# A change to a kernel

A Trainium2 kernel in Tile for eight cores. Each change is traced through the code before it is run; then its result is given, and at the end why.

## The inputs

From the reference program:

~~~python
D_MODEL = 1024
BATCH = 1
SEQ = 256
DEPTH = 2
N_HEADS = 16
HEAD_DIM = D_MODEL // N_HEADS
ROPE_THETA = 10000.0
NORM_EPS = 1e-6
PLE_DIM = 256
N_MIXERS = 2
N_MOBA_LAYERS = (DEPTH + 1) // 2
N_NSA_LAYERS = DEPTH // 2
NEG_INF = -1e30
FORCE_SCORE = 1e30
MOBA_BLOCK = 256
MOBA_TOPK = 3
MOBA_Q_CHUNK = 16
MOBA_IN = 4 * D_MODEL
NSA_KV_GROUPS = 4
NSA_HEADS_PER_GROUP = N_HEADS // NSA_KV_GROUPS
NSA_KV_DIM = NSA_KV_GROUPS * HEAD_DIM
NSA_N_BRANCH = 3
CMP_LEN = 32
CMP_STRIDE = 16
CMP_HIDDEN = 4 * HEAD_DIM
SEL_BLOCK = 64
SEL_TOPN = 16
WINDOW = 512
NSA_Q_CHUNK = 64
NSA_IN = D_MODEL + 2 * NSA_N_BRANCH * NSA_KV_DIM + NSA_N_BRANCH * N_HEADS + D_MODEL
kernel_name = "hybrid_moba_nsa_gated_ple_trunk"
_drawn_inputs = setup_float32
def setup_float32(seed: int = 0) -> dict:
    key = jax.random.key(0)
    ks = jax.random.split(key, 17)
    f32 = jnp.float32
    def nrm(k, shape, scale):
        return jax.random.normal(k, shape, f32) * scale
    def gain(k, shape):
        return 1.0 + 0.01 * jax.random.normal(k, shape, f32)
    return {
        "x": nrm(ks[0], (BATCH, SEQ, D_MODEL), 1.0),
        "p": nrm(ks[1], (DEPTH, BATCH, SEQ, PLE_DIM), 1.0),
        "norm_gain": gain(ks[2], (DEPTH, D_MODEL)),
        "moba_w_in": nrm(ks[3], (N_MOBA_LAYERS, D_MODEL, MOBA_IN), D_MODEL ** -0.5),
        "moba_q_gain": gain(ks[4], (N_MOBA_LAYERS, HEAD_DIM)),
        "moba_k_gain": gain(ks[5], (N_MOBA_LAYERS, HEAD_DIM)),
        "moba_w_out": nrm(ks[6], (N_MOBA_LAYERS, D_MODEL, D_MODEL), D_MODEL ** -0.5),
        "nsa_w_in": nrm(ks[7], (N_NSA_LAYERS, D_MODEL, NSA_IN), D_MODEL ** -0.5),
        "nsa_q_gain": gain(ks[8], (N_NSA_LAYERS, HEAD_DIM)),
        "nsa_k_gain": gain(ks[9], (N_NSA_LAYERS, NSA_N_BRANCH, HEAD_DIM)),
        "nsa_cmp_pe": nrm(ks[10], (N_NSA_LAYERS, 2, CMP_LEN, HEAD_DIM), 0.1),
        "nsa_cmp_w1": nrm(ks[11], (N_NSA_LAYERS, 2, CMP_LEN * HEAD_DIM, CMP_HIDDEN), (CMP_LEN * HEAD_DIM) ** -0.5),
        "nsa_cmp_w2": nrm(ks[12], (N_NSA_LAYERS, 2, CMP_HIDDEN, HEAD_DIM), CMP_HIDDEN ** -0.5),
        "nsa_w_out": nrm(ks[13], (N_NSA_LAYERS, D_MODEL, D_MODEL), D_MODEL ** -0.5),
        "ple_w_proj": nrm(ks[14], (DEPTH, PLE_DIM, D_MODEL), PLE_DIM ** -0.5),
        "ple_gate_gain": gain(ks[15], (DEPTH, D_MODEL)),
        "ple_w_gate": nrm(ks[16], (DEPTH, D_MODEL, D_MODEL), D_MODEL ** -0.5),
    }
def setup_float32(seed=0):
    import zlib
    import numpy as np
    out = dict(_drawn_inputs(seed))
    spreads = {}
    factors = {'norm_gain': 8.0,
     'moba_q_gain': 8.0,
     'moba_k_gain': 8.0,
     'nsa_q_gain': 8.0,
     'nsa_k_gain': 8.0,
     'nsa_cmp_pe': 3.937,
     'ple_gate_gain': 8.0}
    for name, (base, spread) in spreads.items():
        noise = np.random.default_rng([zlib.crc32(name.encode()), seed]).standard_normal(out[name].shape)
        drawn = base * np.exp(spread * noise) if base else spread * noise
        out[name] = __import__('jax').numpy.asarray(drawn.astype(out[name].dtype))
    for name, factor in factors.items():
        out[name] = (out[name] * factor).astype(out[name].dtype)
    return out
def setup_inputs():
    return {k: jnp.asarray(v).astype(jnp.bfloat16) for k, v in setup_float32(0).items()}
~~~

## The kernel

This version passes the check below. Parts that the changes do not touch are left out, as marked.

~~~python
import einops
import numpy as np
import ml_dtypes
import concourse.bass as bass
from concourse import mybir
BF = mybir.dt.bfloat16
F16 = mybir.dt.float16
F32 = mybir.dt.float32
ALU = mybir.AluOpType
ACTF = mybir.ActivationFunctionType
AX = mybir.AxisListType
ENG = mybir.EngineType
GROUP = [list(range(8))]
EPS = 1e-6
NEG = -1e30
SIG_MIN = -40.0
def input_shard_spec():
    return {}
def _constants():
    half = 32
    inv = 10000.0 ** (-np.arange(half, dtype=np.float32) / half)
    def tab(pos):
        a = pos.astype(np.float32)[:, None] * inv
        c, s = np.cos(a), np.sin(a)
        return np.concatenate([c, c], 1), np.concatenate([-s, s], 1)
# ... lines 26 to 32 left out
    ropec = np.stack([np.tile(cc.T, (2, 1)), np.tile(cs.T, (2, 1))], 1)
    ident = np.eye(128, dtype=np.float32)
# ... lines 35 to 42 left out
class View:
    def __init__(self, buf, idx, chain):
        self.buf, self.idx, self.chain = buf, idx, chain
    def _next(self, idx, step):
        return View(self.buf, idx, self.chain + (step,))
    def __getitem__(self, key):
        k = key if isinstance(key, tuple) else (key,)
        first = k[0]
        rows = self.idx.shape[0]
        a = 0 if first.start is None else first.start // 32
        b = rows if first.stop is None else -(-first.stop // 32)
        return self._next(self.idx[(slice(a, b),) + k[1:]], ("get", key))
    def rearrange(self, pattern, **sizes):
        return self._next(einops.rearrange(self.idx, pattern, **sizes), ("rearrange", pattern, sizes))
    def unsqueeze(self, axis):
        return self._next(np.expand_dims(self.idx, axis), ("unsqueeze", axis))
    def to_broadcast(self, shape):
        full = (self.idx.shape[0],) + tuple(shape[1:])
        return self._next(np.broadcast_to(self.idx, full), ("to_broadcast", shape))
    def bitcast(self, dtype):
        return self._next(self.idx, ("bitcast", dtype))
    def resolve(self):
        ap = self.buf.real()
        for step in self.chain:
            if step[0] == "get":
                ap = ap[step[1]]
            elif step[0] == "rearrange":
                ap = ap.rearrange(step[1], **step[2])
            elif step[0] == "bitcast":
                ap = ap.bitcast(step[1])
            elif step[0] == "unsqueeze":
                ap = ap.unsqueeze(step[1])
            else:
                ap = ap.to_broadcast(step[1])
        return ap
    @property
    def width(self):
        return int(np.prod(self.idx.shape[1:]))
class Buf:
    def __init__(self, plan, shape, dtype, name, psum):
        self.plan, self.shape, self.dtype, self.name, self.psum = plan, shape, dtype, name, psum
        rows = -(-shape[0] // 32)
        self.idx = np.arange(rows * int(np.prod(shape[1:]))).reshape([rows] + list(shape[1:]))
        self.size = self.idx.size
        self.tile, self.bank, self.left = None, None, 0
        self.hist = []
    def __getitem__(self, key):
        return View(self, self.idx, ())[key]
    def real(self):
        if self.tile is None:
            pool = self.plan.psum_pool if self.psum else self.plan.sbuf_pool
            self.plan.n_tiles += 1
            kw = {"tag": f"bank{self.bank}"} if self.psum else {}
            self.tile = pool.tile(self.shape, self.dtype, name=f"{self.name}_{self.plan.n_tiles}", **kw)
        return self.tile
class Op:
    __slots__ = ("eng", "emit", "dur", "deps", "succ", "prio", "start", "end", "views", "dma", "idx", "gated", "name", "gate", "ndep", "extra", "alts", "bias")
FILL = 0.8
SKEW = 2.0
HOP = {"PE": 0.2, "ACT": 0.15, "DVE": 0.15, "POOL": 0.15, "SP": 0.0}
class Plan:
    def __init__(self, nc, sbuf_pool, psum_pool, banks):
        self.nc, self.sbuf_pool, self.psum_pool, self.banks = nc, sbuf_pool, psum_pool, banks
        self.ops, self.bufs, self.n_tiles = [], [], 0
        self.bias = 0.0
    def buf(self, shape, dtype, name, psum=False):
        b = Buf(self, list(shape), dtype, name, psum)
        self.bufs.append(b)
        return b
    def add(self, eng, emit, dur, writes, reads, dma=0.0, gated=True, name="", after=()):
        op = Op()
        op.eng, op.emit, op.dur, op.dma, op.gated, op.name = eng, emit, dur, dma, gated, name
        op.idx, op.succ, op.deps, op.gate, op.extra = len(self.ops), [], {}, None, 0.0
        op.views = []
        op.alts = [(eng, emit, dur)]
        op.bias = self.bias
        for a in after:
            op.deps[a.idx] = True
        for vs, w in ((writes, True), (reads, False)):
            for v in vs:
                b = v.buf
                op.views.append((b, w))
                if b.psum:
                    mask = np.unique(v.idx // (b.size // b.idx.shape[0]))
                    key = np.zeros(4, bool)
                    key[mask] = True
                else:
                    key = np.zeros(b.size, bool)
                    key[v.idx.ravel()] = True
                keep = []
                for o, ow, ok in b.hist:
                    if o is op:
                        keep.append((o, ow, ok))
                        continue
                    if (w or ow) and (ok & key).any():
                        raw = ow and not w
                        op.deps[o.idx] = op.deps.get(o.idx, False) or raw
                        if w and not (ok & ~key).any():
                            continue
                    keep.append((o, ow, ok))
                keep.append((op, w, key))
                b.hist = keep
        self.ops.append(op)
        return op
    def lag(self, a, b):
        if a.dma:
            return 0.35 if a.eng == "POOL" and not a.name.startswith("load") else 2.0 if a.gated else 1.0
        if a.eng == b.eng:
            return 0.1 if a.eng in ("ACT", "DVE", "POOL") and b.deps[a.idx] else 0.0
        return HOP[a.eng]
    def issue(self, nc, fill, pw):
        pe = 0.5
        last = {"DVE": 0.0, "POOL": 0.0}
        for op in self.plan_order():
            if op.eng == "PE":
                for _ in range(int((op.start - pe) * FILL / (0.125 if pe > 3.0 else 0.25))):
                    nc.tensor.matmul(fill[:], lhsT=pw[:, 0:128].resolve(), rhs=pw[:, 0:256].resolve(), start=True, stop=True)
                pe = op.end
            if op.gate is not None:
                (nc.vector if last["DVE"] > last["POOL"] else nc.gpsimd).memset(op.gate.resolve(), 0.0)
            if op.eng in last:
                last[op.eng] = op.start
            op.emit()
    def plan_order(self):
        best, reserve = None, []
        for _ in range(4):
            order = self.schedule(reserve)
            end = max(o.end for o in order)
            if best is None or end < best[0]:
                best = (end, [(o, o.start, o.end, o.eng, o.emit, [(b, b.bank) for b, _ in o.views if b.psum]) for o in order])
            reserve = sorted((o.start + 0.45, o.start + 0.45 + o.dma) for o in order if o.eng == "POOL" and o.dma and not o.name.startswith("load"))
        for o, o.start, o.end, o.eng, o.emit, banks in best[1]:
            for b, b.bank in banks:
                pass
        return [x[0] for x in best[1]]
    def schedule(self, reserve):
        ops = self.ops
        for b in self.bufs:
            b.bank, b.left = None, 0
        for op in ops:
            op.succ = []
            op.eng, op.emit, op.dur = op.alts[0]
        for op in ops:
            for d in op.deps:
                ops[d].succ.append(op)
            op.ndep = len(op.deps)
            for b in {id(b): b for b, _ in op.views if b.psum}.values():
                b.left += 1
        for op in reversed(ops):
            op.prio = op.dur + op.dma + max((self.lag(op, s) + s.prio for s in op.succ), default=0.0) + op.extra
        ready = [op for op in ops if op.ndep == 0]
        free = {}
# ... lines 195 to 199 left out
        def ready_at(op):
            return max((ops[d].end + self.lag(ops[d], op) for d in op.deps), default=0.0)
        for op in ready:
            rt[op.idx] = ready_at(op)
        while ready:
            hold = {}
            for op in ready:
                if len(op.alts) > 1:
                    op.eng, op.emit, op.dur = min(op.alts, key=lambda a: max(rt[op.idx], free.get(a[0], 0.0)) + a[2])
                t = max(rt[op.idx], free.get(op.eng, 0.0))
                need = [b for b, _ in op.views if b.psum and b.bank is None]
                if need:
                    if not banks:
                        continue
                    t = max(t, min(bank_free[k] for k in banks) + 0.2)
                if op.dma and op.eng == "SP" and op.gated:
                    t = max(t, dma_free - (1.3 if t < 17.0 else 0.8))
                    for r0, r1 in reserve:
                        d0 = max(t + 0.96, dma_free)
                        if d0 < r1 and d0 + op.dma > r0 + 0.1:
                            t = max(t, r1 - 0.96)
                hold.setdefault(op.eng, []).append((t, -op.prio - op.bias, op))
            pick = None
            for eng, lst in hold.items():
                t0 = min(x[0] for x in lst)
                cand = min((x for x in lst if x[0] <= t0 + 0.03), key=lambda x: x[1])
                better = [x for x in lst if x[0] < cand[0] + cand[2].dur * 0.7 and x[1] < cand[1] - 1.0]
                if better:
                    cand = min(better, key=lambda x: x[1])
                if pick is None or cand[0] < pick[0]:
                    pick = cand
            assert pick is not None, "no PSUM bank left"
            t, _, op = pick
            for b, _ in op.views:
                if b.psum and b.bank is None:
                    k = min(banks, key=lambda k: bank_free[k])
                    banks.remove(k)
                    b.bank = k
            op.start = t
            free[op.eng] = t + op.dur
            op.end = t + op.dur
            if op.dma:
                d0 = max(t + op.dur + (0.35 if op.eng == "POOL" else 0.9), dma_free)
                dma_free = d0 + op.dma
                op.end = dma_free
            for b in {id(b): b for b, _ in op.views if b.psum}.values():
                b.left -= 1
                if b.left == 0:
                    banks.append(b.bank)
                    bank_free[b.bank] = op.end
            order.append(op)
            ready.remove(op)
            for s in op.succ:
                s.ndep -= 1
                if s.ndep == 0:
                    rt[s.idx] = ready_at(s)
                    ready.append(s)
        order.sort(key=lambda o: (o.start, o.idx))
        return order
def width(args, kw):
    for k in ("in_", "in0"):
        v = kw.get(k)
        if isinstance(v, View):
            return v.width
    return kw["out"].width if "out" in kw else args[0].width
class Engine:
    def __init__(self, plan, name, real, cost):
        self.plan, self.name, self.real, self.cost = plan, name, real, cost
    def prepare(self, method, args, kw):
        writes, reads = [], []
        for i, a in enumerate(args):
# ... lines 271 to 276 left out
        def res(a):
            return a.resolve() if isinstance(a, View) else a
        def emit():
            return fn(*[res(a) for a in args], **{k: res(a) for k, a in kw.items()})
        return emit, self.cost(method, args, kw), writes, reads
    def __getattr__(self, method):
        def call(*args, **kw):
            emit, cost, writes, reads = self.prepare(method, args, kw)
            return self.plan.add(self.name, emit, cost, writes, reads, name=f"{method}:{writes[0].buf.name if writes else ''}")
        return call
def either(*calls):
    eng, method, kw = calls[0]
    op = getattr(eng, method)(**kw)
    for eng, method, kw in calls[1:]:
        emit, cost, _, _ = eng.prepare(method, (), kw)
        op.alts.append((eng.name, emit, cost))
    return op
def cost_pe(method, args, kw):
    n = kw["rhs"].width if "rhs" in kw else 128
    return max(0.018, n * 0.00062)
def cost_act(method, args, kw):
    if method == "preload_act_table_set":
        return 1.28
    return (0.1 if method == "activation" else 0.05) + width(args, kw) / 1150.0 + (0.09 if "accum_out" in kw else 0.0)
def fast16(args, kw):
    return all(v.buf.dtype != F32 and not v.buf.psum for v in list(args) + list(kw.values()) if isinstance(v, View) and v.width > 4)
def cost_dve(method, args, kw):
    n = width(args, kw)
    if method == "scalar_tensor_tensor":
        return 0.14 + n * 0.00102
    if fast16(args, kw):
        return 0.07 + n * (0.0003 if method in ("tensor_scalar", "tensor_copy", "memset") else 0.00052)
    return 0.07 + n * 0.00104
def cost_pool(method, args, kw):
    n = width(args, kw)
    return 0.1 + n * (0.001 if method in ("tensor_copy", "memset") else 0.0021 if n < 600 else 0.0018)
def kernel(tc, ins, outs):
    from contextlib import ExitStack
    with ExitStack() as es:
        es.enter_context(tc.manual_schedule(engines={ENG.SP, ENG.Pool, ENG.Activation, ENG.DVE, ENG.PE}))
        _kernel(tc, ins, outs, es)
def _kernel(tc, ins, outs, es):
# ... lines 319 to 326 left out
    V, S = Engine(plan, "DVE", nc.vector, cost_dve), Engine(plan, "ACT", nc.scalar, cost_act)
    G, T = Engine(plan, "POOL", nc.gpsimd, cost_pool), Engine(plan, "PE", nc.tensor, cost_pe)
    def sb(shape, dtype, name):
        return plan.buf(shape, dtype, name)
    def ps(shape, dtype, name):
        return plan.buf(shape, dtype, name, psum=True)
    fill = plan.psum_pool.tile([128, 256], F32, name="fill", tag="bank7")
    def load(dst, in_, run=512, eng="SP", gated=True, after=()):
        q = {"SP": nc.sync, "ACT": nc.scalar, "POOL": nc.gpsimd}[eng]
        size = dst.width * dst.buf.shape[0] * (4 if dst.buf.dtype == F32 else 2)
        dur = {"SP": 0.06, "ACT": 0.7, "POOL": 0.53}[eng]
        def emit():
            q.dma_start(out=dst.resolve(), in_=in_() if callable(in_) else in_)
# ... lines 340 to 343 left out
    TS = [slice(0, 128), slice(128, 256)]
    x = ins["x"][0]
    xr = sb([128, 2, 1024], BF, name="xr")
# ... lines 347 to 355 left out
    ident = cbf[:, 0:128]
# ... lines 357 to 366 left out
    def read_core():
        core["id"] = nc.sync.partition_id()
    core_op = plan.add("SP", read_core, 0.6, [], [], name="core")
    core_op.extra = 600.0
    def own_cols(src, base=0, n=128):
        return lambda: src[:, :, bass.ds(core["id"] * n + base, n)]
    def group_cols(src, base):
        return lambda: src[:, :, bass.ds((core["id"] // 2) * 64 + base, 64)]
    w0 = sb([128, 8, 4, 128], BF, name="w0")
    w0d = ins["moba_w_in"][0].rearrange("(c p) (j n) -> p c j n", p=128, j=4)
    def load_w0(j, c0, n, gated):
        load(w0[:, c0:c0 + n, j], own_cols(w0d[:, c0:c0 + n, j]), run=256, gated=gated, after=[core_op]).extra = 300.0 - j // 2 * 100
# ... lines 379 to 386 left out
    for l in range(2):
        wo.append(sb([128, 8, 128], BF, name=f"wo{l}"))
        wpj.append(sb([128, 2, 128], BF, name=f"wpj{l}"))
        wg.append(sb([128, 8, 128], BF, name=f"wg{l}"))
    def cols(dst, src, half=False):
        d_ = src.rearrange("(c p) n -> p c n", p=128)
        if half:
            for c in (0, 4):
                load(dst[:, c:c + 4], own_cols(d_[:, c:c + 4]), run=256, after=[core_op])
        else:
            load(dst[:], own_cols(d_), run=256, after=[core_op])
# ... lines 398 to 415 left out
    for dst, src in ((384, 0), (448, 1)):
# ... lines 417 to 419 left out
    for dst, src in ((128, 2), (192, 4), (256, 3), (320, 5)):
# ... lines 421 to 437 left out
    cols(wpj[1], ins["ple_w_proj"][1])
    cols(wo[1], ins["nsa_w_out"][0], True)
    cols(wg[1], ins["ple_w_gate"][1], True)
    pw = sb([128, 512], BF, name="pw")
    V.memset(pw[:], 0.0).extra = 900.0
# ... lines 443 to 446 left out
    q1z = sb([128, 2, 256], F16, name="q1z")
    V.memset(q1z[:], 0.0)
    def copy(out, in_):
        return either((S, "copy", dict(out=out, in_=in_)), (V, "tensor_copy", dict(out=out, in_=in_)))
    def scaled_copy(out, in_, scale):
        return either((S, "activation", dict(out=out, in_=in_, func=ACTF.Copy, scale=scale)), (V, "tensor_scalar", dict(out=out, in0=in_, scalar1=scale, scalar2=None, op0=ALU.mult)))
    def mul(out, in0, in1):
        kw = dict(out=out, in0=in0, in1=in1, op=ALU.mult)
        return either((V, "tensor_tensor", kw), (G, "tensor_tensor", kw))
    def square(out, in_):
        return either((S, "activation", dict(out=out, in_=in_, func=ACTF.Square)), (V, "tensor_tensor", dict(out=out, in0=in_, in1=in_, op=ALU.mult)))
    def rsq(o, i, scale, bias):
        S.activation(out=o, in_=i, func=ACTF.Ln, scale=scale, bias=bias)
        S.activation(out=o, in_=o, func=ACTF.Exp, scale=-0.5)
    def sigm(o, a):
        S.activation(out=o, in_=a, func=ACTF.Exp, scale=-1.0)
        S.activation(out=o, in_=o, func=ACTF.Ln, bias=1.0)
        S.activation(out=o, in_=o, func=ACTF.Exp, scale=-1.0)
    gps = ps([128, 16], BF, name="gps")
    T.transpose(gps[:], gr[:, 0], ident[0:16, 0:16])
    gT = sb([128, 32], F32, name="gT")
    V.tensor_copy(out=gT[:, 0:16], in_=gps[:])
    id16 = sb([128, 128], F16, name="id16")
    V.tensor_copy(out=id16[:], in_=ident)
    ex = sb([128, 2], F32, name="ex")
    def xstat(t):
        junk = sb([128, 1024], BF, name=f"junk{t}")
        S.activation(out=junk[:], in_=xr[:, t], func=ACTF.Square, accum_out=ex[:, t:t + 1])
    xstat(0)
    hi = sb([128, 8, 256], F16, name="hi")
    lo = sb([128, 8, 256], F16, name="lo")
    groups = [(0,), (1, 2), (3, 4), (5, 6), (7,)]
    xts = []
    for cs_ in groups:
        xt = ps([128, 2, 256], BF, name="xt")
        for i, c in enumerate(cs_):
            for t in range(2):
                T.transpose(xt[:, i, TS[t]], xr[:, t, c * 128:(c + 1) * 128], ident)
        xts.append(xt)
    gps2 = ps([128, 16], BF, name="gps2")
    T.transpose(gps2[:], gr[:, 1], ident[0:16, 0:16])
    for cs_, xt in zip(groups, xts):
        for i, c in enumerate(cs_):
            S.activation(out=hi[:, c], in_=xt[:, i], func=ACTF.Copy, scale=gT[:, c:c + 1])
        for i, c in enumerate(cs_):
            V.scalar_tensor_tensor(out=lo[:, c], in0=xt[:, i], scalar=gT[:, c:c + 1], in1=hi[:, c], op0=ALU.mult, op1=ALU.subtract)
    xstat(1)
    V.tensor_copy(out=gT[:, 16:32], in_=gps2[:])
    def tables(name, gl):
        tb = sb([128, 2, 2, len(gl), 64], F32, name=name)
        for h, gi in enumerate(gl):
            if h and gl[h - 1] == gi:
                G.tensor_copy(out=tb[:, :, :, h], in_=tb[:, :, :, h - 1])
                continue
            def g_(s_):
                return hg[:, gi, s_].unsqueeze(1).to_broadcast([128, 2, s_.stop - s_.start])
# ... lines 503 to 506 left out
    G.tensor_scalar(out=hg[:, 0], in0=hg[:, 0], scalar1=0.125, scalar2=None, op0=ALU.mult)
# ... lines 508 to 516 left out
    V.tensor_scalar(out=epsx[:], in0=ex[:], scalar1=EPS / 1024, scalar2=EPS * EPS, op0=ALU.mult, op1=ALU.add)
    rv = sb([128, 2], F32, name="rv")
    rxo = sb([128, 2], F32, name="rxo")
    class NR:
        def __init__(self, src, eps_ap, A, B, nh, np_):
            self.eps, self.A, self.B, self.nh, self.np = eps_ap, A, B, nh, np_
            self.x = sb([128, 4, 64], F32, name="nrx")[0:np_, 0:nh]
            self.sq = sb([128, 4, 64], F32, name="nrs")[0:np_, 0:nh]
            self.ss = sb([128, 4], F32, name="nrss")[0:np_, 0:nh]
            self.u1 = sb([128, 4, 64], F32, name="nru1")[0:np_, 0:nh]
            self.u2 = sb([128, 4, 64], F32, name="nru2")[0:np_, 0:nh]
            copy(self.x, src)
        def square(self):
            square(self.sq, self.x)
        def rot(self, eng):
            mul(self.u2[:, :, 0:32], self.x[:, :, 32:64], self.B[:, :, 0:32])
            mul(self.u2[:, :, 32:64], self.x[:, :, 0:32], self.B[:, :, 32:64])
        def cosm(self, eng=None):
            mul(self.u1, self.x, self.A)
        def red(self):
            V.tensor_reduce(out=self.ss, in_=self.sq, axis=AX.X, op=ALU.add)
        def rstd(self):
            rsq(self.ss, self.ss, 1.0 / 64, self.eps)
        def add(self):
            V.tensor_tensor(out=self.u1, in0=self.u1, in1=self.u2, op=ALU.add)
        def scaled(self, out):
            V.tensor_tensor(out=out, in0=self.u1, in1=self.ss.unsqueeze(2).to_broadcast([self.np, self.nh, 64]), op=ALU.mult)
    v0 = sb([128, 2, 128], F16, name="v0")
    qT = sb([128, 2, 256], F16, name="qT")
    kT = sb([128, 2, 2, 256], F16, name="kT")
    nr0, cat0 = [None] * 2, [None] * 2
    def nr0_make(t):
        nr0[t] = NR(qkv[t][:, 0:256].rearrange("p (h d) -> p h d", d=64), epsx[:, t:t + 1], tab0[:, 0, t], tab0[:, 1, t], 4, 128)
        cat0[t] = sb([128, 4, 3, 64], F16, name="cat")
    us0 = [None] * 2
    def nr0_scale(t):
        us0[t] = sb([128, 4, 64], F32, name="us0")
        nr0[t].scaled(us0[t][:])
        copy(cat0[t][:, :, 0], us0[t][:])
    def nr0_low(t):
        cat = cat0[t]
        V.tensor_tensor(out=cat[:, :, 1], in0=us0[t][:], in1=cat[:, :, 0], op=ALU.subtract)
        V.tensor_copy(out=cat[:, 2:4, 2], in_=cat[:, 2:4, 0])
    def qk_T(t):
        cat = cat0[t]
        ptq = ps([128, 2, 128], F16, name="ptq")
        ptk = ps([128, 4, 128], F16, name="ptk")
        for h in range(2):
            T.transpose(ptq[:, h], cat[:, h, 0:2].rearrange("p a d -> p (a d)"), id16[:])
        for h in range(2):
            T.transpose(ptk[:, 2 * h], cat[:, 2 + h, 0:2].rearrange("p a d -> p (a d)"), id16[:])
            T.transpose(ptk[:, 2 * h + 1], cat[:, 2 + h, 1:3].rearrange("p a d -> p (a d)"), id16[:])
        copy(qT[:, :, TS[t]], ptq[:])
        copy(kT[:, :, :, TS[t]], ptk[:].rearrange("p (h a) n -> p h a n", a=2))
    nmx = sb([128, 4], F32, name="nmx0")
    den = sb([128, 4], F32, name="den0")
    def scores0(t):
        n = (t + 1) * 128
        s_ = ps([128, 2, 256], F32, name="s0")
        for h in range(2):
            T.matmul(s_[:, h, 0:n], lhsT=qT[:, h, TS[t]], rhs=kT[:, h, 0, 0:n], start=True, stop=False)
            T.matmul(s_[:, h, 0:n], lhsT=qT[:, h, TS[t]], rhs=kT[:, h, 1, 0:n], start=False, stop=False)
            T.matmul(s_[:, h, TS[t]], lhsT=ident, rhs=caus, start=False, stop=True)
        V.tensor_reduce(out=nmx[:, 2 * t:2 * t + 2], in_=s_[:, :, 0:n], axis=AX.X, op=ALU.max, negate=True)
        return s_
    def exps0(t, s_):
        n = (t + 1) * 128
        P = sb([128, 2, 256], F16, name="P")
        for h in range(2):
            i = 2 * t + h
            S.activation(out=P[:, h, 0:n], in_=s_[:, h, 0:n], func=ACTF.Exp, bias=nmx[:, i:i + 1], accum_out=den[:, i:i + 1])
        return P
    def probs_T(t, P, name):
        pt = ps([128, 2, 2, 128], F16, name="ptP")
        for h in range(2):
            for kb in range(t + 1):
                T.transpose(pt[:, h, kb], P[:, h, kb * 128:(kb + 1) * 128], id16[:])
        return pt
    def probs_out(t, pt, name):
        PT = sb([128, 2, 2, 128], F16, name=name)
        for h in range(2):
            copy(PT[:, h, 0:t + 1], pt[:, h, 0:t + 1])
        return PT
    def pv0(t, PT):
        o = ps([128, 2, 64], F32, name="o0")
        for h in range(2):
            for kb in range(t + 1):
                T.matmul(o[:, h], lhsT=PT[:, h, kb], rhs=v0[:, kb, h * 64:(h + 1) * 64], start=(kb == 0), stop=(kb == t))
        return o
    oall = [sb([128, 8, 256], F16, name=f"oall{l}") for l in range(2)]
    xall = [sb([128, 2, 8, 130], F16, name=f"xall{l}") for l in range(2)]
    hall = sb([128, 2, 8, 130], F16, name="hall")
    fin = sb([128, 2, 8, 128], BF, name="fin")
    cx = ExitStack()
    state = {}
    def open_cx():
        state["cc"] = cx.enter_context(tc.collective(replica_groups=GROUP, shared_outs=[b.real()[:] for b in oall + xall + [hall, fin]], sems=12))
    cx_op = plan.add("POOL", open_cx, 0.2, [], [], name="open")
    cx_op.extra = 500.0
    nsem = [0]
    def gather(dst, src, first=0.0):
        k = nsem[0]
        nsem[0] += 1
        def emit():
            cc = state["cc"]
            inc = cc.remote_dma_broadcast_einops(dst.resolve(), src.resolve(), remote_sem=cc.sems[k], repeat="R p f -> S p R f")
            cc.wait_inc(cc.sems[k], inc, acquire=[dst.resolve()])
        plan.add("POOL", emit, 0.1, [dst], [src], dma=0.73, name="gather:" + dst.buf.name, after=[cx_op]).extra = first
    pT = sb([128, 2, 2, 256], BF, name="pT")
    pp = sb([128, 2, 2, 128], F32, name="pp")
    def proj(l):
        pTp = ps([128, 2, 256], BF, name="pTp")
        for a in range(2):
            for t in range(2):
                T.transpose(pTp[:, a, TS[t]], pr[:, 2 * l + t, a * 128:(a + 1) * 128], ident)
        copy(pT[:, l], pTp[:])
        pj = ps([128, 2, 128], F32, name="pj")
        for t in range(2):
            for a in range(2):
                T.matmul(pj[:, t], lhsT=pT[:, l, a, TS[t]], rhs=wpj[l][:, a], start=(a == 0), stop=(a == 1))
        copy(pp[:, l], pj[:])
    wgs = [sb([128, 8, 128], F16, name=f"wgs{l}") for l in range(2)]
    def scale_w(eng, dst, src, gcol, n):
        for c in range(0, 8, 2):
            eng.tensor_tensor(out=dst[:, c:c + 2], in0=src[:, c:c + 2], in1=gT[:, gcol + c:gcol + c + 2].unsqueeze(2).to_broadcast([128, 2, n]), op=ALU.mult)
    def send_cols(dst, rows):
        pay = sb([128, 130], F16, name="pay")
        stat = sb([128, 1], F32, name="stat")
        junk = sb([128, 128], F16, name="sqj")
        S.activation(out=junk[:], in_=rows, func=ACTF.Square, accum_out=stat[:])
        V.tensor_copy(out=pay[:, 128:129].bitcast(BF), in_=stat[:])
        V.tensor_tensor(out=pay[:, 129:130].bitcast(BF), in0=stat[:], in1=pay[:, 128:129].bitcast(BF), op=ALU.subtract)
        p_ = ps([128, 128], F16, name="colp")
        T.transpose(p_[:], rows, id16[:])
        copy(pay[:, 0:128], p_[:])
        gather(dst, pay[:])
    def out_proj(l, t, xin, x1, x1h):
        yps = ps([128, 128], F32, name="yps")
        for r in range(8):
            T.matmul(yps[:], lhsT=oall[l][:, r, TS[t]], rhs=wo[l][:, r], start=(r == 0), stop=(r == 7))
        V.scalar_tensor_tensor(out=x1h[:, t], in0=yps[:], scalar=8.0, in1=xin[:, t], op0=ALU.mult, op1=ALU.add)
        send_cols(xall[l][:, t], x1h[:, t])
        V.scalar_tensor_tensor(out=x1[:, t], in0=yps[:], scalar=8.0, in1=xin[:, t], op0=ALU.mult, op1=ALU.add)
    def sumsq(src, t):
        ss = sb([128, 1], F32, name="ss")
        V.tensor_reduce(out=ss[:], in_=src[:, t, :, 128:130].bitcast(BF), axis=AX.XY, op=ALU.add)
        return ss
    def gate_mm(l, t):
        gt = ps([128, 128], F32, name="gtp")
        for c in range(8):
            T.matmul(gt[:], lhsT=xall[l][:, t, c, 0:128], rhs=wgs[l][:, c], start=(c == 0), stop=(c == 7))
        return gt, sumsq(xall[l], t)
    def gate_act(l, t, gs):
        gt, ss = gs
        rsq(ss[:], ss[:], 1.0 / 1024, epsc[:, 0:1])
        ga = sb([128, 128], F32, name="ga")
        V.tensor_scalar(out=ga[:], in0=gt[:], scalar1=ss[:], scalar2=SIG_MIN, op0=ALU.mult, op1=ALU.max)
        sigm(ga[:], ga[:])
        V.tensor_tensor(out=ga[:], in0=ga[:], in1=pp[:, l, t], op=ALU.mult)
        return ga
# ... lines 677 to 682 left out
    def scale_w1(c0, c1):
        for c in range(c0, c1):
            V.tensor_scalar(out=w1s[:, c], in0=w1[:, c], scalar1=gT[:, 8 + c:9 + c], scalar2=None, op0=ALU.mult)
    def x2_out(t, ga):
        V.tensor_tensor(out=x2h[:, t], in0=ga[:], in1=x1a[:, t], op=ALU.add)
        send_cols(hall[:, t], x2h[:, t])
        V.tensor_tensor(out=x2[:, t], in0=ga[:], in1=x1a[:, t], op=ALU.add)
    tab1 = sb([128, 2, 2, 4, 64], F32, name="tab1")
    def table1(h, gi):
        def g_(s_):
            return hg[:, gi, s_].unsqueeze(1).to_broadcast([128, 2, s_.stop - s_.start])
        V.tensor_tensor(out=tab1[:, 0, :, h], in0=rope[:, :, 0], in1=g_(slice(0, 64)), op=ALU.mult)
        V.tensor_tensor(out=tab1[:, 1, :, h, 0:32], in0=rope[:, :, 1, 0:32], in1=g_(slice(32, 64)), op=ALU.mult)
        V.tensor_tensor(out=tab1[:, 1, :, h, 32:64], in0=rope[:, :, 1, 32:64], in1=g_(slice(0, 32)), op=ALU.mult)
    peT = sb([128, 2, 16], BF, name="peT")
    wk2 = sb([128, 2, 2, 2, 64], BF, name="wk2")
    AT = sb([128, 2, 15], F32, name="AT")
# ... lines 700 to 702 left out
        V.tensor_copy(out=peT[:].rearrange("p k i -> p (k i)"), in_=pep[:])
# ... lines 704 to 707 left out
        G.tensor_tensor(out=AT[:], in0=ropec[:], in1=gk[:].unsqueeze(2).to_broadcast([128, 2, 15]), op=ALU.mult)
# ... lines 709 to 712 left out
    def vzproj(t):
        vz[t] = ps([128, 256], F32, name="vz")
        for c in range(8):
            T.matmul(vz[t][:], lhsT=hi[:, c, TS[t]], rhs=w0[:, c, 2:4].rearrange("p j n -> p (j n)"), start=(c == 0), stop=(c == 7))
    def vz_out(t):
        scaled_copy(v0[:, t], vz[t][:, 0:128], rv[:, t:t + 1])
        V.tensor_scalar(out=zs[:, t, 0], in0=vz[t][:, 128:256], scalar1=rx[:, t:t + 1], scalar2=SIG_MIN, op0=ALU.mult, op1=ALU.max)
    def z_gate(t):
        sigm(zs[:, t, 1], zs[:, t, 0])
        mul(zs[:, t, 0], zs[:, t, 0], zs[:, t, 1])
    def og0(t, o):
        for h in range(2):
            hs = slice(h * 64, (h + 1) * 64)
            V.scalar_tensor_tensor(out=ogt[0][:, t, hs], in0=o[:, h], scalar=den[:, 2 * t + h:2 * t + h + 1], in1=zs[:, t, 0, hs], op0=ALU.mult, op1=ALU.mult)
    def send_o(l, t):
        p_ = ps([128, 128], F16, name="ogp")
        T.transpose(p_[:], ogt[l][:, t], id16[:])
        copy(ogT[l][:, t], p_[:])
        gather(oall[l][:, :, TS[t]], ogT[l][:, t])
    def rden(t):
        V.reciprocal(out=den[:, 2 * t:2 * t + 2], in_=den[:, 2 * t:2 * t + 2])
# ... lines 734 to 754 left out
    V.tensor_scalar(out=rv[:], in0=rx[:], scalar1=1.0 / 8, scalar2=None, op0=ALU.mult)
# ... lines 756 to 783 left out
    V.tensor_scalar(out=hg[:, 2], in0=hg[:, 2], scalar1=0.125, scalar2=None, op0=ALU.mult)
# ... lines 785 to 795 left out
    G.tensor_copy(out=tab1[:, :, :, 1], in_=tab1[:, :, :, 0])
# ... lines 797 to 804 left out
    sg = sb([128, 2, 134], F32, name="sg")
    def proj1_a(t):
        st = ps([128, 128], F32, name="st")
        for c in range(8):
            T.matmul(st[:], lhsT=hall[:, t, c, 0:128], rhs=w1s[:, c, 384:512], start=(c == 0), stop=(c == 7))
        return st
    def proj1_b(t):
        q1 = ps([128, 384], F32, name="q1")
        for c in range(8):
            T.matmul(q1[:], lhsT=hall[:, t, c, 0:128], rhs=w1s[:, c, 0:384], start=(c == 0), stop=(c == 7))
        return q1
    def proj1_c(t):
        st = ps([128, 134], F32, name="zgp")
        for c in range(8):
            T.matmul(st[:, 0:134], lhsT=hall[:, t, c, 0:128], rhs=wzgs[:, c], start=(c == 0), stop=(c == 7))
        return st
    def stat1(t):
        ss = sumsq(hall, t)
        V.tensor_scalar(out=eps1[:, t:t + 1], in0=ss[:], scalar1=EPS / 1024, scalar2=EPS * EPS, op0=ALU.mult, op1=ALU.add)
        rsq(rc[:, t:t + 1], ss[:], 1.0 / 1024, epsc[:, 0:1])
        V.tensor_scalar(out=rcv[:, t:t + 1], in0=rc[:, t:t + 1], scalar1=1.0 / 8, scalar2=None, op0=ALU.mult)
    def zg1(t, st):
        V.tensor_scalar(out=zg[:, t], in0=st[:, 0:134], scalar1=rc[:, t:t + 1], scalar2=SIG_MIN, op0=ALU.mult, op1=ALU.max)
    def gate1(t):
        sigm(sg[:, t], zg[:, t])
        mul(zg[:, t, 0:128], zg[:, t, 0:128], sg[:, t, 0:128])
    def nr1_make(t, q1):
        return NR(q1[:, 0:256].rearrange("p (h d) -> p h d", d=64), eps1[:, t:t + 1], tab1[:, 0, t], tab1[:, 1, t], 4, 128)
    def qk1(t, nr):
        cat = sb([128, 5, 64], F16, name="cat1")
        nr.scaled(cat[:, 0:4])
        V.tensor_copy(out=cat[:, 4], in_=cat[:, 2])
# ... lines 837 to 843 left out
    E = sb([128, 2, 16, 8], F16, name="E")
    def vals1(t, q1):
        scaled_copy(v1[:, t].rearrange("p a b -> p (a b)"), q1[:, 256:384], rcv[:, t:t + 1])
    def kvcmp(t, st):
# ... lines 848 to 853 left out
        for a in range(2):
            pq = slice(a * 64, (a + 1) * 64)
            copy(E[pq, :, 8 * t:8 * t + 8], pk[pq, :, :, a].rearrange("p k (n i) -> p k n i", i=8))
    def scores1(t, br, nmx):
        n = (t + 1) * 128
        s_ = ps([128, 2, 256], F32, name="s1")
        for h in range(2):
            T.matmul(s_[:, h, 0:n], lhsT=q1z[:, h, TS[t]], rhs=k1T[:, (br + h) % 2, 0:n], start=True, stop=False)
            T.matmul(s_[:, h, TS[t]], lhsT=ident, rhs=caus, start=False, stop=True)
        V.tensor_reduce(out=nmx[:, 2 * br:2 * br + 2], in_=s_[:, :, 0:n], axis=AX.X, op=ALU.max, negate=True)
        return s_
    def exps1(t, br, s_, nmx, P):
        n = (t + 1) * 128
        for h in range(2):
            i = 2 * br + h
            S.activation(out=P[:, h, 0:n], in_=s_[:, h, 0:n], func=ACTF.Exp, bias=nmx[:, i:i + 1], accum_out=den1[:, t, h, 1 + br:2 + br])
            weight(t, br, h, P[:, h, 0:n])
    def weight(t, br, h, p):
        V.reciprocal(out=cf[:, t, h, br + 1:br + 2], in_=den1[:, t, h, br + 1:br + 2])
        V.tensor_scalar(out=p, in0=p, scalar1=cf[:, t, h, br + 1:br + 2], scalar2=sg[:, t, 129 + 3 * h + br:130 + 3 * h + br], op0=ALU.mult, op1=ALU.mult)
    hp = ps([128, 2, 2, 15], F32, name="hp")
    def hidden_pe(kv):
        for a in range(2):
            for i in range(16):
                T.matmul(hp[:, kv, a], lhsT=cw1[:, kv, i, a * 128:(a + 1) * 128], rhs=peT[:, kv, i:i + 1].to_broadcast([128, 15]), start=(kv == 0 and a == 0 and i == 0), stop=False)
    def hidden(kv):
        for a in range(2):
            for i in range(16):
                n0 = i // 8
                T.matmul(hp[:, kv, a], lhsT=cw1[:, kv, i, a * 128:(a + 1) * 128], rhs=E[:, kv, n0:n0 + 15, i % 8], start=False, stop=(kv == 1 and a == 1 and i == 15))
    def gelu():
        ht = sb([128, 2, 2, 15], F32, name="ht")
        S.activation(out=ht[:], in_=hp[:], func=ACTF.Square, scale=0.044715 ** 0.5)
        V.scalar_tensor_tensor(out=ht[:].rearrange("p k a n -> p (k a n)"), in0=ht[:].rearrange("p k a n -> p (k a n)"), scalar=1.0, in1=hp[:].rearrange("p k a n -> p (k a n)"), op0=ALU.add, op1=ALU.mult)
        V.tensor_scalar(out=ht[:], in0=ht[:], scalar1=2 * 0.7978845608028654, scalar2=SIG_MIN, op0=ALU.mult, op1=ALU.max)
        sigm(ht[:], ht[:])
        hd = sb([128, 2, 2, 15], F16, name="hd")
        V.tensor_tensor(out=hd[:], in0=hp[:], in1=ht[:], op=ALU.mult)
        return hd
# ... lines 893 to 895 left out
    def cmp_keys(hd):
        ck = ps([128, 2, 15], F32, name="ck")
        for r in range(2):
            for a in range(2):
                T.matmul(ck[:, r], lhsT=wk2[:, a, r].rearrange("p o d -> p (o d)"), rhs=hd[:, 0, a], start=(a == 0), stop=(a == 1))
        S.activation(out=sqk[:], in_=ck[0:64, 0], func=ACTF.Square)
        u = sb([128, 2, 15], F32, name="uc")
        V.tensor_tensor(out=u[:], in0=ck[:], in1=AT[:], op=ALU.mult)
        V.tensor_tensor(out=kcT[:], in0=u[:, 0], in1=u[:, 1], op=ALU.add)
    def cmp_stat():
        ssk = ps([128, 15], F32, name="ssk")
        T.matmul(ssk[:], lhsT=ones[0:64], rhs=sqk[:], start=True, stop=True)
        rsq(rsc[:], ssk[:], 1.0 / 64, epsc[:, 0:1])
    def cmp_vals(hd):
        ckv = ps([16, 64], F32, name="ckv")
        for a in range(2):
            T.matmul(ckv[0:15], lhsT=hd[:, 1, a], rhs=cw2[:, 1, a], start=(a == 0), stop=(a == 1))
        S.activation(out=vcc[0:15], in_=ckv[0:15], func=ACTF.Copy, scale=1.0 / 8)
    nmx1 = [sb([128, 4], F32, name=f"nmx1{t}") for t in range(2)]
    den1 = sb([128, 2, 2, 3], F32, name="den1")
    cf = sb([128, 2, 2, 3], F32, name="cf")
    P1t = [[sb([128, 2, 256], F16, name=f"P1{br}{t}") for br in range(2)] for t in range(2)]
    PTt = [[None, None], [None, None]]
    vcc = sb([16, 64], F16, name="vcc")
    PcT = sb([16, 2, 2, 128], F16, name="PcT")
    Pc = sb([128, 2, 2, 16], F16, name="Pc")
    Pcs = sb([128, 2, 2, 15], F32, name="Pcs")
    mc = sb([128, 4], F32, name="mc")
    def cmp_scores():
        scp = ps([128, 4, 15], F32, name="scp")
        for t in range(2):
            for h in range(2):
                T.matmul(scp[:, 2 * t + h], lhsT=q1z[:, h, TS[t]], rhs=kcT[:], start=True, stop=False)
                T.matmul(scp[:, 2 * t + h], lhsT=ident, rhs=cneg[:, t, 0:15], start=False, stop=True)
        return scp
    def cmp_soft(scp):
        sc = Pcs[:].rearrange("p t h n -> p (t h) n")
        V.tensor_tensor(out=sc, in0=scp[:], in1=rsc[:].unsqueeze(1).to_broadcast([128, 4, 15]), op=ALU.mult)
        V.tensor_reduce(out=mc[:], in_=sc, axis=AX.X, op=ALU.max)
        V.tensor_tensor(out=sc, in0=sc, in1=mc[:].unsqueeze(2).to_broadcast([128, 4, 15]), op=ALU.subtract)
        S.activation(out=Pc[:, :, :, 0:15], in_=Pcs[:], func=ACTF.Exp)
        V.tensor_reduce(out=den1[:, :, :, 0], in_=Pc[:, :, :, 0:15], axis=AX.X, op=ALU.add)
        V.reciprocal(out=cf[:, :, :, 0], in_=den1[:, :, :, 0])
    def cmp_weight(t):
        V.tensor_tensor(out=cf[:, t, :, 0], in0=cf[:, t, :, 0], in1=sg[:, t, 128:134].rearrange("p (h b) -> p h b", b=3)[:, :, 0], op=ALU.mult)
        if t == 0:
            V.tensor_scalar(out=cf[:, t, :, 0], in0=cf[:, t, :, 0], scalar1=valid0, scalar2=None, op0=ALU.mult)
        V.tensor_tensor(out=Pc[:, t, :, 0:15], in0=Pc[:, t, :, 0:15], in1=cf[:, t, :, 0].unsqueeze(2).to_broadcast([128, 2, 15]), op=ALU.mult)
    ptcs = [None, None]
    def cmp_T(t):
        ptc = ps([16, 2, 128], F16, name="ptc")
        for h in range(2):
            T.transpose(ptc[0:15, h], Pc[:, t, h, 0:15], id16[:])
        copy(PcT[0:15, t], ptc[0:15])
    def pv1(t):
        o = ps([128, 2, 64], F32, name="o1")
        for h in range(2):
            for br in range(2):
                for kb in range(t + 1):
                    T.matmul(o[:, h], lhsT=PTt[t][br][:, h, kb], rhs=v1[:, kb, br], start=(br == 0 and kb == 0), stop=False)
            T.matmul(o[:, h], lhsT=PcT[0:15, t, h], rhs=vcc[0:15], start=False, stop=True)
        return o
    def og1(t, o):
        V.tensor_tensor(out=ogt[1][:, t], in0=o[:].rearrange("p h d -> p (h d)"), in1=zg[:, t, 0:128], op=ALU.mult)
    def biased(fn, pos=0):
        def run(*args):
            plan.bias = SKEW * (1 - args[pos])
            r = fn(*args)
            plan.bias = 0.0
            return r
        return run
# ... lines 967 to 1043 left out
    def x4_out(t, ga):
        V.tensor_tensor(out=x4[:, t], in0=ga[:], in1=x3[:, t], op=ALU.add)
        gather(fin[:, t], x4[:, t])
# ... lines 1047 to 1060 left out
~~~

## The check

Each version is built for the chip and then run in the instruction-level simulator with its race detector on. The run must end, and the outputs must be finite and agree with the reference within bounds. A version can fail by a data race, a semaphore race, a deadlock, NaN or inf, wrong values, a read of memory that it has not written, or a refusal by the build. The simulator fills memory that was never written with NaN and refuses most reads of bytes that still belong to an earlier tile. Tile gives a tile its slot at its first write; tiles of one tag take their slots in the order in which the code first writes them, while other ready work may be reordered; a deadlock over slots is found when the kernel is built.

## Change 1, to the kernel above

~~~diff
--- before.py
+++ after.py
@@ -99,7 +99,7 @@
     __slots__ = ("eng", "emit", "dur", "deps", "succ", "prio", "start", "end", "views", "dma", "idx", "gated", "name", "gate", "ndep", "extra", "alts", "bias")
 FILL = 0.8
 SKEW = 2.0
-HOP = {"PE": 0.2, "ACT": 0.15, "DVE": 0.15, "POOL": 0.15, "SP": 0.0}
+HOP = {"PE": 0.2, "ACT": 0.14, "DVE": 0.14, "POOL": 0.15, "SP": 0.0}
 class Plan:
     def __init__(self, nc, sbuf_pool, psum_pool, banks):
         self.nc, self.sbuf_pool, self.psum_pool, self.banks = nc, sbuf_pool, psum_pool, banks
@@ -118,7 +118,7 @@
         op.bias = self.bias
         for a in after:
             op.deps[a.idx] = True
-        for vs, w in ((writes, True), (reads, False)):
+        for vs, w in ((reads, False), (writes, True)):
             for v in vs:
                 b = v.buf
                 op.views.append((b, w))
@@ -132,7 +132,8 @@
                 keep = []
                 for o, ow, ok in b.hist:
                     if o is op:
-                        keep.append((o, ow, ok))
+                        if not (w and not (ok & ~key).any()):
+                            keep.append((o, ow, ok))
                         continue
                     if (w or ow) and (ok & key).any():
                         raw = ow and not w
@@ -148,14 +149,14 @@
         if a.dma:
             return 0.35 if a.eng == "POOL" and not a.name.startswith("load") else 2.0 if a.gated else 1.0
         if a.eng == b.eng:
-            return 0.1 if a.eng in ("ACT", "DVE", "POOL") and b.deps[a.idx] else 0.0
-        return HOP[a.eng]
+            return 0.13 if a.eng in ("ACT", "DVE", "POOL") and b.deps[a.idx] else 0.0
+        return HOP[a.eng] + (0.02 if b.eng in ("PE", "POOL") and a.eng != "PE" else 0.0)
     def issue(self, nc, fill, pw):
         pe = 0.5
         last = {"DVE": 0.0, "POOL": 0.0}
         for op in self.plan_order():
             if op.eng == "PE":
-                for _ in range(int((op.start - pe) * FILL / (0.125 if pe > 3.0 else 0.25))):
+                for _ in range(int((op.start - pe) * FILL / 0.125 if pe > 3.0 else (op.start - pe) / 0.22)):
                     nc.tensor.matmul(fill[:], lhsT=pw[:, 0:128].resolve(), rhs=pw[:, 0:256].resolve(), start=True, stop=True)
                 pe = op.end
             if op.gate is not None:
@@ -178,7 +179,7 @@
     def schedule(self, reserve):
         ops = self.ops
         for b in self.bufs:
-            b.bank, b.left = None, 0
+            b.bank, b.left, b.readers = None, 0, {}
         for op in ops:
             op.succ = []
             op.eng, op.emit, op.dur = op.alts[0]
@@ -207,6 +208,11 @@
                 if len(op.alts) > 1:
                     op.eng, op.emit, op.dur = min(op.alts, key=lambda a: max(rt[op.idx], free.get(a[0], 0.0)) + a[2])
                 t = max(rt[op.idx], free.get(op.eng, 0.0))
+                for b, w in op.views:
+                    if b.psum and op.eng != "PE":
+                        for e, x in b.readers.items():
+                            if e != op.eng:
+                                t = max(t, x + 0.15)
                 need = [b for b, _ in op.views if b.psum and b.bank is None]
                 if need:
                     if not banks:
@@ -244,6 +250,8 @@
                 op.end = dma_free
             for b in {id(b): b for b, _ in op.views if b.psum}.values():
                 b.left -= 1
+                if op.eng != "PE":
+                    b.readers[op.eng] = op.end
                 if b.left == 0:
                     banks.append(b.bank)
                     bank_free[b.bank] = op.end
@@ -297,13 +305,15 @@
 def cost_act(method, args, kw):
     if method == "preload_act_table_set":
         return 1.28
-    return (0.1 if method == "activation" else 0.05) + width(args, kw) / 1150.0 + (0.09 if "accum_out" in kw else 0.0)
+    return (0.12 if method == "activation" else 0.05) + width(args, kw) / 1150.0 + (0.09 if "accum_out" in kw else 0.0)
 def fast16(args, kw):
     return all(v.buf.dtype != F32 and not v.buf.psum for v in list(args) + list(kw.values()) if isinstance(v, View) and v.width > 4)
 def cost_dve(method, args, kw):
     n = width(args, kw)
     if method == "scalar_tensor_tensor":
-        return 0.14 + n * 0.00102
+        return max(0.2, 0.07 + n * 0.00125)
+    if method == "tensor_copy" and kw["in_"].buf.psum and kw["in_"].buf.dtype != F32:
+        return 0.07 + n * 0.00052
     if fast16(args, kw):
         return 0.07 + n * (0.0003 if method in ("tensor_scalar", "tensor_copy", "memset") else 0.00052)
     return 0.07 + n * 0.00104
@@ -453,6 +463,9 @@
     def mul(out, in0, in1):
         kw = dict(out=out, in0=in0, in1=in1, op=ALU.mult)
         return either((V, "tensor_tensor", kw), (G, "tensor_tensor", kw))
+    def arith(out, in0, in1, op):
+        kw = dict(out=out, in0=in0, in1=in1, op=op)
+        return either((V, "tensor_tensor", kw), (G, "tensor_tensor", kw))
     def square(out, in_):
         return either((S, "activation", dict(out=out, in_=in_, func=ACTF.Square)), (V, "tensor_tensor", dict(out=out, in0=in_, in1=in_, op=ALU.mult)))
     def rsq(o, i, scale, bias):
@@ -478,10 +491,10 @@
     groups = [(0,), (1, 2), (3, 4), (5, 6), (7,)]
     xts = []
     for cs_ in groups:
-        xt = ps([128, 2, 256], BF, name="xt")
+        xt = ps([128, 2, 256], F32, name="xt")
         for i, c in enumerate(cs_):
             for t in range(2):
-                T.transpose(xt[:, i, TS[t]], xr[:, t, c * 128:(c + 1) * 128], ident)
+                T.matmul(xt[:, i, TS[t]], lhsT=xr[:, t, c * 128:(c + 1) * 128], rhs=ident, start=True, stop=True)
         xts.append(xt)
     gps2 = ps([128, 16], BF, name="gps2")
     T.transpose(gps2[:], gr[:, 1], ident[0:16, 0:16])
@@ -538,9 +551,9 @@
         def rstd(self):
             rsq(self.ss, self.ss, 1.0 / 64, self.eps)
         def add(self):
-            V.tensor_tensor(out=self.u1, in0=self.u1, in1=self.u2, op=ALU.add)
+            arith(self.u1, self.u1, self.u2, ALU.add)
         def scaled(self, out):
-            V.tensor_tensor(out=out, in0=self.u1, in1=self.ss.unsqueeze(2).to_broadcast([self.np, self.nh, 64]), op=ALU.mult)
+            arith(out, self.u1, self.ss.unsqueeze(2).to_broadcast([self.np, self.nh, 64]), ALU.mult)
     v0 = sb([128, 2, 128], F16, name="v0")
     qT = sb([128, 2, 256], F16, name="qT")
     kT = sb([128, 2, 2, 256], F16, name="kT")
@@ -555,8 +568,8 @@
         copy(cat0[t][:, :, 0], us0[t][:])
     def nr0_low(t):
         cat = cat0[t]
-        V.tensor_tensor(out=cat[:, :, 1], in0=us0[t][:], in1=cat[:, :, 0], op=ALU.subtract)
-        V.tensor_copy(out=cat[:, 2:4, 2], in_=cat[:, 2:4, 0])
+        arith(cat[:, :, 1], us0[t][:], cat[:, :, 0], ALU.subtract)
+        either(*[(e, "copy" if e is S else "tensor_copy", dict(out=cat[:, 2:4, 2], in_=cat[:, 2:4, 0])) for e in (V, G, S)])
     def qk_T(t):
         cat = cat0[t]
         ptq = ps([128, 2, 128], F16, name="ptq")
@@ -604,8 +617,8 @@
                 T.matmul(o[:, h], lhsT=PT[:, h, kb], rhs=v0[:, kb, h * 64:(h + 1) * 64], start=(kb == 0), stop=(kb == t))
         return o
     oall = [sb([128, 8, 256], F16, name=f"oall{l}") for l in range(2)]
-    xall = [sb([128, 2, 8, 130], F16, name=f"xall{l}") for l in range(2)]
-    hall = sb([128, 2, 8, 130], F16, name="hall")
+    xall = [sb([128, 2, 8, 129], F16, name=f"xall{l}") for l in range(2)]
+    hall = sb([128, 2, 8, 129], F16, name="hall")
     fin = sb([128, 2, 8, 128], BF, name="fin")
     cx = ExitStack()
     state = {}
@@ -640,12 +653,9 @@
         for c in range(0, 8, 2):
             eng.tensor_tensor(out=dst[:, c:c + 2], in0=src[:, c:c + 2], in1=gT[:, gcol + c:gcol + c + 2].unsqueeze(2).to_broadcast([128, 2, n]), op=ALU.mult)
     def send_cols(dst, rows):
-        pay = sb([128, 130], F16, name="pay")
-        stat = sb([128, 1], F32, name="stat")
+        pay = sb([128, 129], F16, name="pay")
         junk = sb([128, 128], F16, name="sqj")
-        S.activation(out=junk[:], in_=rows, func=ACTF.Square, accum_out=stat[:])
-        V.tensor_copy(out=pay[:, 128:129].bitcast(BF), in_=stat[:])
-        V.tensor_tensor(out=pay[:, 129:130].bitcast(BF), in0=stat[:], in1=pay[:, 128:129].bitcast(BF), op=ALU.subtract)
+        S.activation(out=junk[:], in_=rows, func=ACTF.Square, accum_out=pay[:, 128:129].bitcast(BF))
         p_ = ps([128, 128], F16, name="colp")
         T.transpose(p_[:], rows, id16[:])
         copy(pay[:, 0:128], p_[:])
@@ -659,7 +669,7 @@
         V.scalar_tensor_tensor(out=x1[:, t], in0=yps[:], scalar=8.0, in1=xin[:, t], op0=ALU.mult, op1=ALU.add)
     def sumsq(src, t):
         ss = sb([128, 1], F32, name="ss")
-        V.tensor_reduce(out=ss[:], in_=src[:, t, :, 128:130].bitcast(BF), axis=AX.XY, op=ALU.add)
+        V.tensor_reduce(out=ss[:], in_=src[:, t, :, 128:129].bitcast(BF).rearrange("p r o -> p (r o)"), axis=AX.X, op=ALU.add)
         return ss
     def gate_mm(l, t):
         gt = ps([128, 128], F32, name="gtp")
@@ -867,10 +877,9 @@
         for h in range(2):
             i = 2 * br + h
             S.activation(out=P[:, h, 0:n], in_=s_[:, h, 0:n], func=ACTF.Exp, bias=nmx[:, i:i + 1], accum_out=den1[:, t, h, 1 + br:2 + br])
-            weight(t, br, h, P[:, h, 0:n])
-    def weight(t, br, h, p):
-        V.reciprocal(out=cf[:, t, h, br + 1:br + 2], in_=den1[:, t, h, br + 1:br + 2])
-        V.tensor_scalar(out=p, in0=p, scalar1=cf[:, t, h, br + 1:br + 2], scalar2=sg[:, t, 129 + 3 * h + br:130 + 3 * h + br], op0=ALU.mult, op1=ALU.mult)
+        V.reciprocal(out=cf[:, t, :, br + 1], in_=den1[:, t, :, br + 1])
+        V.tensor_tensor(out=cfh[:, t, br], in0=cf[:, t, :, br + 1], in1=sg[:, t, 128:134].rearrange("p (h b) -> p h b", b=3)[:, :, br + 1], op=ALU.mult)
+        V.tensor_tensor(out=P[:, :, 0:n], in0=P[:, :, 0:n], in1=cfh[:, t, br].unsqueeze(2).to_broadcast([128, 2, n]), op=ALU.mult)
     hp = ps([128, 2, 2, 15], F32, name="hp")
     def hidden_pe(kv):
         for a in range(2):
@@ -914,6 +923,7 @@
     nmx1 = [sb([128, 4], F32, name=f"nmx1{t}") for t in range(2)]
     den1 = sb([128, 2, 2, 3], F32, name="den1")
     cf = sb([128, 2, 2, 3], F32, name="cf")
+    cfh = sb([128, 2, 2, 2], F16, name="cfh")
     P1t = [[sb([128, 2, 256], F16, name=f"P1{br}{t}") for br in range(2)] for t in range(2)]
     PTt = [[None, None], [None, None]]
     vcc = sb([16, 64], F16, name="vcc")
~~~

### Trace

**Step 1. Inventory, in diff order.**
- `HOP`, the lags, `cost_act` and `cost_dve` change planner estimates only.
- `add` walks reads before writes, and drops an op's own entry when its write covers it.
- `issue` changes the count of filler matmuls into `fill` (bank7).
- `schedule` gains `b.readers`, which delays a non-PE op on a PSUM buffer another engine touched.
- `arith` lets Pool take `add`, `scaled` and the subtract in `nr0_low`. The `cat` copy there gets V, G and S.
- `xt` becomes F32 and its transposes become matmuls against `ident`.
- `xall`, `hall` and `pay` shrink from 130 to 129 columns. `send_cols` accumulates straight into a BF column. `sumsq` reads that column.
- `weight` is replaced by per-branch arithmetic with a new `cfh` [128,2,2,2] F16.

**Step 2. Does the reversed walk lose a dependency?** Take `sigm(o, a)`'s second call, `Ln` with `out=o, in_=o`. History holds `(Exp, True, key)`. The read pass finds `ow` true and overlap, so `deps[Exp]=True`, then appends `(Ln, False, key)`. The write pass meets `Exp`, keeps the dependency true by the `or`, and drops the covered entry. It meets its own read, covered, and drops that. It appends `(Ln, True, key)`. A later reader or writer overlaps that entry and depends on `Ln`.

For a partial self-overlap, such as a read wider than the write, `(ok & ~key).any()` is true and the read entry stays. For two writes in one op, a dropped first entry is covered by the second key. No ordering is lost; `raw` is only more accurate, and `lag` uses `b.deps[a.idx]`, which still exists.

**Step 3. Can the new schedule break emission order?** `b.readers` is set on every buffer in `self.bufs` before use, and `Buf` has no `__slots__`. The loop only raises `t`. Dependents still start at or after their producers' `end`, and order is sorted by `(start, idx)`, so emission stays topological. A bank's new owner starts at least 0.2 after `bank_free`, as before; the reader rule makes cross-engine readers less likely to finish out of pick order.

The assertion "no PSUM bank left" could in principle react to new estimates. Nothing in the printed lines keeps more buffers alive: `xt` was already one bank each, and no PSUM buffer is added. Part of `schedule` is left out, so this remains a small open risk.

**Step 4. Cost functions.** `kw["in_"].buf` is evaluated only for `tensor_copy` on DVE. Every printed call passes `in_=` a View, for example `V.tensor_copy(out=id16[:], in_=ident)` with `ident = cbf[:, 0:128]`. No attribute error there.

**Step 5. Filler.** The expression parses as `int(A if pe > 3.0 else B)`. A negative value yields an empty range. The writes go to `fill` on bank7 from PE alone, and `pw` is read under the same name, with its memset still at `extra = 900.0`. Closed.

**Step 6. `xt` as F32.** [128,2,256] F32 is 2·256·4 = 2048 bytes, exactly one bank. First trip, group `(0,)`: i=0, t=0 and 1 write columns 0–127 and 128–255; nobody reads i=1. Middle group `(1,2)` fills all four quarters. Last `(7,)` is like the first. Each matmul has `start=True, stop=True`. The Trainium skill's PSUM page says a first matmul clears bits over the whole bank but not data, so a later quarter's start harms only an open accumulation; there is none. `out = lhsT.T @ I` gives xr transposed, exact for bf16. Readers `S.activation` and `V.scalar_tensor_tensor` take one PSUM input each, both legal at fp32.

**Step 7. Pool alternatives.** Is any operand PSUM? `u1`, `u2`, `ss`, `us0`, `cat` and `cat1` all come from `sb`; `self.x` was copied out of PSUM by `copy`, which offers only S and V. So Pool never meets PSUM. Broadcast `in1` on Pool already appears in the `AT` product. Sharing across Q7 cores does not arise: all operands cover the same partitions elementwise. `either` for the `cat` copy uses `copy` for S and `tensor_copy` for V and G, names already used on those engines. Could Pool's in-order queue deadlock behind a gather's `wait_inc`? Emission is topological and the core id enters addresses only, so every core issues the same order; the gather's source is produced by earlier instructions. No cycle.

**Step 8. 129 columns.** Rank slices step 258 bytes; that is element aligned for F16, which the SBUF page requires. `pay[:]` is [128,129] and `xall[l][:, t]` is [128,8,129], so the broadcast pattern matches. Matmuls read `0:128`. Column 128 is written by the ACT accumulator through `bitcast(BF)`, columns 0–127 by `copy`; all 129 have a writer before `gather` reads `pay`. No printed reader of column 129 is left.

**Step 9. BF accumulator output.** Would the build refuse it as low-precision accumulation? The tables page says the accumulator adds fp32 results and that accumulator output works the same for bf16 or fp32 operands. Only the final value is rounded to bf16. A builder check on `accum_out` dtype is not shown; lines 319–326 are left out. This is the main risk of refusal.

**Step 10. `sumsq`.** The slice [128,8,1] is bitcast and merged by `"p r o -> p (r o)"`. On the index array this gives [4,8]. On the real access pattern r steps 129 and o has size 1; a merge across a unit dim is expressible as step 129, count 8. Whether the method accepts it is unprinted, a smaller risk. Reduce over X writes F32.

**Step 11. Precision of the statistic.** One bf16 rounding errs up to about 2^-8 per rank; the sum of eight positive terms stays within 0.4%, and rsqrt halves it to 0.2%. It scales gate arguments, values and `zg`. In `nr1_make` it enters only through `eps1`, which is scaled by 1e-6, so the sharp softmax scores of its own q and k do not feel it. That is below ordinary bf16 rounding of weights. Not a wrong-value fault.

**Step 12. Branch weights.** Old scalar: `sg[..., 129+3h+br]`. New: `128:134` as (h b), index `br+1`, gives 128+3h+br+1, equal. For br=0, h=0: 129; br=1, h=1: 133. `den1[:, t, :, br+1]` is filled by both trips of the h loop before the reciprocal. `cfh[:, t, br]` is [128,2], written before the broadcast read; `n` is 128 for t=0 and 256 for t=1, exactly the written part of `P`. cfh is at most 1 since den is at least 1, so F16 holds it; underflow is harmless. `cfh` is defined beside `den1` and `cf`, which `exps1` already needs. No printed caller of `weight` remains.

**Step 13. Weighing.** No certain fault was met. The riskiest new access is `accum_out=pay[:, 128:129].bitcast(BF)`: its bytes are written before `gather(dst, pay[:])` and its error is small. A builder refusal there, or at the unit-dim merge, is the leading alternative. The forecast is a pass.

Verdict before the run: it passes the check (chance of passing: 76 in 100).

### Result

The version was refused by the build.

~~~text
ValueError: Not accumulating in float32! This might be a precision bug. Fix or silence `with nc.allow_low_precision(reason=...):`
~~~

## Trying a fix

Step 9 names this fault as its main risk. The message gives no line; `accum_out=pay[:, 128:129].bitcast(BF)` in `send_cols` is the only printed accumulator output the change made narrower than F32: `den`, `den1` and `ex` are F32. The repair must sum into an F32 `stat`, then round once into the column.

~~~diff
--- before.py
+++ after.py
@@ -655,6 +655,8 @@
     def send_cols(dst, rows):
         pay = sb([128, 129], F16, name="pay")
+        stat = sb([128, 1], F32, name="stat")
         junk = sb([128, 128], F16, name="sqj")
-        S.activation(out=junk[:], in_=rows, func=ACTF.Square, accum_out=pay[:, 128:129].bitcast(BF))
+        S.activation(out=junk[:], in_=rows, func=ACTF.Square, accum_out=stat[:])
+        V.tensor_copy(out=pay[:, 128:129].bitcast(BF), in_=stat[:])
         p_ = ps([128, 128], F16, name="colp")
         T.transpose(p_[:], rows, id16[:])
~~~

The sum now lands in F32 and `tensor_copy` rounds it into column 128 before `gather` reads `pay`, so the refusal should go. The payload stays 129 wide and the second BF term stays gone. `stat` takes 32 bytes per partition per call (4 of data, padded), as before the change. The remaining risks are the unit-dimension merge in `sumsq`, the 258-byte rows of the broadcast, and the single rounding of the statistic. None looks certain to fail, so a pass is more likely than not. Chance of passing: 77 in 100.

The patched version passed the check.

The run confirms that the refusal came from the accumulator output in `send_cols`, the only operand patched, and that the 129-column payload and the merge in `sumsq` build; the patched version was not run on a chip. The patch cures the fault for the check: the sum is formed in F32 and rounded once. It gives up the direct write into `pay` and brings back one vector copy per send. An F32 `stat` was not the only way past the refusal, as "must" suggests: the message also offers `with nc.allow_low_precision(reason=...)`, which was not run. No other printed place needs mending.

## Why change 1 failed

The deciding rule comes from the message: the `accum_out` of an `activation` must be in float32 unless `nc.allow_low_precision` is declared. Before the change, `send_cols` kept to it by summing into `stat` in F32 and doing the rounding to BF in separate vector instructions.

On a chip. The build refuses this version, so no program exists and nothing reaches a chip.

The trace in hindsight. Step 9 asked the right question, "Would the build refuse it as low-precision accumulation?", and rightly left it open as the main risk of refusal. The engine's fp32 addition, which it offers as evidence, does not bear on the builder's check. It also misreports the activation-table page, whose "work the same" compares one table with another, not bf16 with fp32. The check counts a refusal by the build as a failure, and every printed `accum_out` of the passing kernel goes to an F32 buffer. A change that removes exactly that F32 step, with no `allow_low_precision` in the changed lines, should have been ranked as the failure. Step 13 named it in the leading alternative and went wrong in still forecasting a pass.

Step 10's doubt about the unit-dim merge is answered by the patched version, which keeps that `sumsq` line and passed. Its pass also bears out step 11's conclusion that one rounding of the statistic stays within the bounds. The counts in steps 6, 8 and 12 hold.

To carry over. When a change moves an `activation`'s `accum_out` from float32 to a narrower dtype, expect the builder to refuse it unless low precision is allowed around the call; that the engine adds in fp32 inside does not answer the builder's check on the output dtype.
